# Modulated bidirectional gated recurrence, spatial gating and convolutional feed-forward trunk

A Trainium2 kernel in Tile, and a series of changes to it. Each change is traced through the code, then its result is given.

The kernel handles 2048 tokens in two halves of 1024 and splits the operands of its projections into a high and a low F32R part. `run_banks` walks a list of projection banks: each sums eight `k` steps in a PSUM tile of tag `pj` and hands it to a sink on the other engines. Side work sits in the queues `hg_q`, `bg_q` and `df_q` as generators that yield waits, and `later` delays single closures, so that it is issued between matmuls. Order comes from the dependences between tile accesses in issue order, from the slots of each tag, and from instructions passed to `pin`. Later phases apply the output projection, a second norm, the up projection, a convolution, the down projection and the final norm.

## The inputs

The reference program's inputs, by name, type and shape:

~~~text
x: float32 [1, 2048, 1024]
c: float32 [1, 1024]
ctx: float32 [1, 256, 1024]
c_ctx: float32 [1024]
w_ada: float32 [1, 1024, 6144]
b_ada: float32 [1, 6144]
norm_mix: float32 [1, 1024]
norm_ffn: float32 [1, 1024]
w_in: float32 [1, 1024, 3584]
lb_logits_fwd: float32 [1, 512]
lb_logits_bwd: float32 [1, 512]
hg_norm: float32 [1, 512]
sgu_norm_g: float32 [1, 512]
sgu_norm_b: float32 [1, 512]
w_spatial: float32 [1, 4, 128, 128]
b_spatial: float32 [1, 4, 128]
w_out: float32 [1, 1024, 1024]
w_up: float32 [1, 1024, 5632]
conv_w: float32 [1, 3, 3, 2816]
conv_b: float32 [1, 2816]
w_down: float32 [1, 2816, 1024]
norm_final: float32 [1024]
~~~

## The kernel

This version passes the check below. Parts that the changes do not touch are left out, as marked.

~~~python
from contextlib import ExitStack
import numpy as np
import concourse.bass as bass
from concourse import mybir
from concourse.masks import make_identity
from concourse._compat import with_exitstack
F32 = mybir.dt.float32
F32R = mybir.dt.float32r
BF16 = mybir.dt.bfloat16
U8 = mybir.dt.uint8
AF = mybir.ActivationFunctionType
ALU = mybir.AluOpType
PSUM = bass.MemoryType.PSUM
DRAM = bass.MemoryType.DRAM
P = 128
D = 1024
NK = D // P
SEQ = 2048
TH = SEQ // 2
NCH = TH // P
CTX = 256
HW = 512
NH = 4
FF = 2816
NF = FF // P
GW = 64
RH = TH // GW
EPS = 1e-6
LV = [1, 2, 4, 8, 16, 32, 64]
SB = 32
NB_ = LV.index(SB)
AL = 512
def level_masks():
# ... lines 34 to 40 left out
    return np.ascontiguousarray(np.stack(m, 1).reshape(P, 8 * P).astype(np.float32))
def view(t, off, dims):
    return bass.AP(t.tensor, t.offset + off, [list(t.ap[0])] + [list(d) for d in dims])
class Tensor:
    def __init__(self, engine):
        self.engine, self.t = engine, 0.0
# ... lines 47 to 59 left out
def tile_trunk(ctx, tc, x, c, cx, c_ctx, w_ada, b_ada, norm_mix, norm_ffn, w_in, hg_norm, sgu_g, sgu_b,
               w_sp, b_sp, w_out, w_up, conv_w, conv_b, w_down, norm_final, masks, out):
    nc = tc.nc
    V, S, G, T = nc.vector, nc.scalar, nc.gpsimd, Tensor(nc.tensor)
# ... lines 64 to 68 left out
    cst = ctx.enter_context(tc.tile_pool(name="cst", bufs=1))
    dr = ctx.enter_context(tc.tile_pool(name="dr", bufs=1, space=DRAM))
    ident = cst.tile([P, P], F32, name="ident")
    make_identity(nc, ident)
    ones = cst.tile([P, P], F32, name="ones")
    G.memset(ones, 1.0)
    vec = cst.tile([P, 50], F32, name="vec")
    taps = cst.tile([P, 9 * NF], F32, name="taps")
    mhalf = cst.tile([P, 8], F32, name="mhalf")
    G.memset(mhalf, -0.5)
    nmix, nffn, hgn, sgg, sgb, cvb = (vec[:, 0:8], vec[:, 8:16], vec[:, 16:20], vec[:, 20:24], vec[:, 24:28], vec[:, 28:50])
    a1 = cst.tile([P, 2, 8], F32, name="a1")
    s1 = cst.tile([P, 2, 8], F32, name="s1")
    a2 = cst.tile([P, 8], F32, name="a2")
    s2 = cst.tile([P, 8], F32, name="s2")
    cs2 = cst.tile([P, 8, 2], F32, name="cs2")
    g_d = dr.tile([2, D], F32, name="g_d")
    oT_d = [dr.tile([P, NK, TH], F32, name=f"oT{hh}") for hh in range(2)]
    xh_d = dr.tile([P, NK, TH], F32, name="xh_d")
    xl_d = dr.tile([P, NK, TH], F32, name="xl_d")
    wo_d = dr.tile([P, NK, 2, D], F32, name="wo_d")
    wd_d = [dr.tile([P, 2, D], F32, name=f"wd{j}") for j in range(NF // 2)]
    xn_d = [dr.tile([P, D], F32, name=f"xn{i}") for i in range(2 * NCH)]
    def rstd(pool, ss, n, scale, bias=EPS, keep=lambda i: i):
        r = pool.tile([P, 8], F32, tag="rs", name="rs", bufs=2)
        keep(G.tensor_scalar(out=r[:, :n], in0=ss, scalar1=scale, scalar2=bias, op0=ALU.mult, op1=ALU.add))
        r2 = pool.tile([P, 8], F32, tag="rs2", name="rs2", bufs=4)
        G.tensor_tensor(out=r2[:, :n], in0=r[:, :n], in1=mhalf[:, :n], op=ALU.pow)
        return r2
    def split(hi, lo, raw, eng=None, keep=lambda i: i):
        keep(S.copy(hi, raw))
        (eng or G).tensor_sub(lo, raw, hi.bitcast(F32))
    def mm3(ps, lhi, llo, rhi, rlo, first, last):
# ... lines 102 to 107 left out
        def add(self, g):
            self.tasks.append(g)
        def later(self, fn, wait):
            self.soon.append((T.t + wait, fn))
# ... lines 112 to 127 left out
        def drain(self):
            while self.tasks:
                self.step()
        def flush(self):
            while self.soon:
                todo, self.soon = self.soon, []
                for _, fn in todo:
                    fn()
# ... lines 136 to 141 left out
    with es1:
        ps = es1.enter_context(tc.tile_pool(name="ps1", bufs=1, space=PSUM, reuse_waits="tile"))
        p1 = es1.enter_context(tc.tile_pool(name="p1", bufs=1, reuse_waits="tile"))
        pm = es1.enter_context(tc.tile_pool(name="pm", bufs=1, reuse_waits="tile"))
        pk = esk.enter_context(tc.tile_pool(name="pk", bufs=1, side="right", reuse_waits="tile"))
        ph = esh.enter_context(tc.tile_pool(name="ph", bufs=1, side="right", reuse_waits="tile"))
        wa = [p1.tile([P, NK, TH], F32, tag=t, name="wa", align_bytes=AL) for t in ("xl", "xh")]
        wsT = pm.tile([P, NH, P], F32, name="wsT")
        rh = pm.tile([P, NH, P], F32, name="rh")
        msk = pm.tile([P, NB_, SB], U8, name="msk")
        hf = [pm.tile([P, P], F32, name=f"hf{h}") for h in range(NH)]
        hb = [pm.tile([P, P], F32, name=f"hb{h}") for h in range(NH)]
        tb0 = [pm.tile([P, NCH], F32, name=f"tb0_{h}") for h in range(NH)]
        def bank(tag):
            return ps.tile([P, 512], F32, tag=tag, name=tag, bufs={"pj": 3, "sc": 2, "mi": 3}[tag])
        raws, turn = {"w": [0, 1, 2], "b": [1, 2]}, {"w": 0, "b": 0}
        def raw_tile(use="b"):
            turn[use] += 1
            return p1.tile([P, D], F32, tag=f"raw{raws[use][(turn[use] - 1) % len(raws[use])]}", name="raw")
        w_raw, w_free = {}, [0, 1]
        def load_raw(key):
            raw = raw_tile("w").rearrange("p (k c) -> p k c", c=P)
            ld(raw, w_in[:, key[0]:key[0] + P].rearrange("(k p) c -> p k c", p=P))
            w_raw[key] = raw
        w_late = []
        def split_w(key, late=False):
            if key not in w_raw:
                load_raw(key)
            raw, at = w_raw[key], w_free.pop(0)
            hi = p1.tile([P, NK, P], F32R, tag=f"whi{at}", name="whi", align_bytes=AL)
            lo = p1.tile([P, NK, P], F32R, tag=f"wlo{at}", name="wlo", align_bytes=AL)
            S.copy(hi, raw)
            def low():
                i = V.tensor_sub(lo, raw, hi.bitcast(F32))
                if late:
                    pin(i)
                del w_raw[key]
            w_late.append(low)
            if not late:
                split_low()
            return hi, lo, at
        def split_low():
            while w_late:
                w_late.pop(0)()
        def put(dst, src, wait=2.5):
            hg_q.later(lambda: pin(st(dst, src)), wait)
        def x_sums():
            return pm.tile([P, 8], F32, tag="xss", name="xss", bufs=2)
        def x_square(xs, ss, i0=0, keep=pin):
            for i, xt in enumerate(xs):
                jk = pm.tile([P, D], BF16, tag="acc", name="xjk")
                keep(S.activation(jk, xt, AF.Square, accum_out=ss[:, i0 + i:i0 + i + 1]))
        def x_scale(xs, ss, keep=pin):
            r = rstd(pm, ss[:, :len(xs)], len(xs), 1.0 / D, keep=keep)
            for i, xt in enumerate(xs):
                keep(V.tensor_scalar(out=xt, in0=xt, scalar1=r[:, i:i + 1], scalar2=None, op0=ALU.mult))
        def modulate(fl, pt, which, k, eng):
            if eng is S:
                S.activation(fl, pt, AF.Identity, bias=s1[:, which, k:k + 1], scale=a1[:, which, k:k + 1])
# ... lines 201 to 203 left out
        def x_mod(pt, k, hi, lo, n, eng):
            fl = pm.tile([P, 512], F32, tag="sig", name="xfl", bufs=2)
# ... lines 206 to 209 left out
        cc = pm.tile([P, 2, 8], F32, name="cc")
        ld(cc[:, 0, :], c[0].rearrange("(p k) -> p k", k=8))
        ld(cc[:, 1, :], c_ctx.rearrange("(p k) -> p k", k=8))
        sg = pm.tile([P, 2, 8], F32, name="sg")
# ... lines 214 to 217 left out
        acc = ph.tile([P, 2, 512], F32, tag="S", name="acc")
        cw = ph.tile([P, 8 * SB + 34], F32, tag="qs", name="cw")
# ... lines 220 to 234 left out
        def ada_copy(g):
            S.copy(acc[:, g % 2, :], pa.pop(g))
        def ada_columns(g):
            pv = bank("pj")
            for j in range(4):
                T.matmul(pv[:, 2 * j:2 * j + 2], acc[:, g % 2, j * P:(j + 1) * P], sel, start=True, stop=True)
            sl = slice(4 * (g % 2), 4 * (g % 2) + 4)
            cols = view(pv, 0, [[1, 2], [2, 4]])
            if g < 2:
                V.tensor_add(s1[:, :, sl], cols, view(bcol, 4 * g, [[0, 2], [1, 4]]))
            else:
                V.tensor_mul(a1[:, :, sl], cols, view(nmix, 4 * (g % 2), [[0, 2], [1, 4]]))
                V.tensor_add(a1[:, :, sl], a1[:, :, sl], view(nb, 4 * (g % 2), [[0, 2], [1, 4]]))
# ... lines 248 to 251 left out
        chl = pk.tile([P, NK, CTX], F32R, tag="F", name="ch", align_bytes=AL)
        cll = ph.tile([P, NK, CTX], F32R, tag="Q", name="cl", align_bytes=AL)
        def ctx_mods(k0):
            fls = [pm.tile([P, 512], F32, tag="sig", name="xfl", bufs=2) for i in range(2)]
            def part(i, n, eng):
                modulate(fls[i][:, n * CTX:(n + 1) * CTX], pct[k0 // 2 + i][:, n * CTX:(n + 1) * CTX], 1, k0 + 2 * i + n, eng)
            def hi(i):
                S.copy(chl[:, k0 + 2 * i:k0 + 2 * i + 2, :], fls[i].rearrange("p (k c) -> p k c", c=CTX))
            def lo(i):
                k = slice(k0 + 2 * i, k0 + 2 * i + 2)
                V.tensor_sub(cll[:, k, :], fls[i].rearrange("p (k c) -> p k c", c=CTX), chl[:, k, :].bitcast(F32))
            part(0, 0, V)
            part(0, 1, S)
            hi(0)
            part(1, 0, V)
            part(1, 1, S)
            lo(0)
            hi(1)
            lo(1)
        def key_tile(tag, shape=(P, TH), dtype=F32, name="K"):
            return pk.tile(list(shape), dtype, tag=tag, name=name, bufs=3 if tag == "M" else 2, align_bytes=AL)
        xg = [ph.tile([P, D], F32, tag="vt", name="xg", bufs=2) for i in range(2)]
        xg += [ph.tile([P, D], F32, tag="sgt", name="xg"), key_tile("R", name="xg")]
        x_rows = [x[i * P:(i + 1) * P, :] for i in range(2 * NCH)]
        with tc.manual_schedule():
# ... lines 277 to 279 left out
            vr = pm.tile([66, P], F32, tag="gu", name="vr", bufs=2)
# ... lines 281 to 323 left out
            opened[0, 0] = bank("pj")
            w_products(opened[0, 0][:, :CTX], nxt[0, CTX], chl, cll, slice(0, CTX), 0, 4)
            nxt[HW, CTX] = split_w((HW, CTX))
            ada_products(1, 1)
            ada_copy(1)
            ada_columns(1)
            ctx_mods(4)
            xss = x_sums()
            x_square(xg[:2], xss, keep=lambda i: i)
        xl = p1.tile([P, NK, TH], F32R, tag="xl", name="xl", align_bytes=AL)
        xh = p1.tile([P, NK, TH], F32R, tag="xh", name="xh", align_bytes=AL)
        def x_first(g0, xs):
            for k in range(NK):
                pt = bank("mi")
                for i in range(4):
                    pin(T.transpose(pt[:, i * P:(i + 1) * P], xs[i][:, k * P:(k + 1) * P], ident))
                sl = slice(g0 * P, g0 * P + 512)
                x_mod(pt, k, xh[:, k, sl], xl[:, k, sl], 512, S if k % 2 else V)
                if k % 2:
                    yield 1.6
        done = set()
        def x_start():
            xs = [key_tile(t, name="xk") for t in "MMMR"]
            ss = x_sums()
            x_square(xg[2:], ss)
            yield 1.0
            x_scale(xg[:2], xss)
            for i in (0, 1):
                pin(ld(xs[i], x_rows[4 + i]))
            yield 1.0
            x_scale(xg[2:], ss)
            for i in (2, 3):
                pin(ld(xs[i], x_rows[4 + i]))
            yield 1.0
            ss2 = x_sums()
            for i, w in enumerate(x_first(0, xg)):
                if i in (1, 2):
                    x_square(xs[2 * i - 2:2 * i], ss2, 2 * i - 2)
                if i == 3:
                    x_scale(xs, ss2)
                yield w
            done.add("x0a")
            yield 3.0
            yield from x_first(4, xs)
            df_q.add(marked(misc(), "misc"))
        def x_second():
            xs = [key_tile("M", name="xk2") for i in range(2)]
            sps = [key_tile(t, (P, 2, 512), F32R, "sp") for t in "MR"]
            n = 0
            for g in range(0, NCH, 2):
                for i in range(2):
                    ld(xs[i], x_rows[NCH + g + i])
                yield 5.0
                ss = x_sums()
                x_square(xs, ss)
                yield 2.0
                x_scale(xs, ss)
                yield 2.5
                for k in range(0, NK, 2):
                    pt = bank("mi")
                    for kk in range(2):
                        for i in range(2):
                            o = kk * 256 + i * P
                            pin(T.transpose(pt[:, o:o + P], xs[i][:, (k + kk) * P:(k + kk + 1) * P], ident))
                    sp = sps[n % 2]
                    n += 1
                    for kk in range(2):
                        sl = slice(kk * 256, kk * 256 + 256)
                        x_mod(pt[:, sl], k + kk, sp[:, 0, sl], sp[:, 1, sl], 256, S)
                    for t, d in ((0, xh_d), (1, xl_d)):
                        st(d[:, k:k + 2, g * P:g * P + 256], sp[:, t, :].bitcast(F32).rearrange("p (k c) -> p k c", k=2))
                    yield 2.2
        def misc():
            mf = pm.tile([P, NB_, SB], F32, tag="gu", name="mf", bufs=2)
            for i in range(0, P, SB):
                ld(mf[i:i + SB], masks.rearrange("p (l j) -> p l j", j=P)[i:i + SB, :NB_, i:i + SB])
            V.tensor_copy(msk, mf)
            yield 1.0
            wsr = pm.tile([P, NH, P], F32, tag="nt", name="wsr", bufs=2)
            ld(wsr, w_sp[0].rearrange("h p q -> p h q"))
            bsb = pm.tile([P, NH, P], F32, tag="nt", name="bsb", bufs=2)
            ld(bsb, b_sp[0:1].broadcast_to([P, NH, P]))
            yield 5.0
            pv = bank("mi")
            for h in range(NH):
                T.transpose(pv[:, h * P:(h + 1) * P], wsr[:, h, :], ident)
            V.tensor_copy(wsT, pv.rearrange("p (h q) -> p h q", q=P))
            yield 2.5
            pv = bank("mi")
            for h in range(NH):
                T.matmul(pv[:, h * P:(h + 1) * P], ones, wsT[:, h, :], start=True, stop=True)
            for h in range(NH):
                V.scalar_tensor_tensor(out=rh[:, h, :], in0=pv[:, h * P:(h + 1) * P], scalar=sgb[:, h:h + 1],
                                       in1=bsb[:, h, :], op0=ALU.mult, op1=ALU.add)
            yield 0.0
        def conv_taps():
            cw = conv_w[0].rearrange("a b (f p) -> (a b f) p", p=P)
            for i in range(2):
                tr = raw_tile()[:99, :P]
                ld(tr, cw[i * 99:(i + 1) * 99, :])
                yield 5.0
                pv = bank("mi")
                T.transpose(pv[:, :99], tr, ident[:99, :99])
                V.tensor_copy(taps[:, i * 99:(i + 1) * 99], pv[:, :99])
        def level_update(arr, W, B, tot, kk):
            n = W // (2 * B)
            nb = W // B
            o = view(arr, 0, [[2 * B, n], [W + B, 2], [1, B]])
            if kk:
                t = view(tot, nb + 1, [[2, n], [-(nb + 1), 2], [0, B]])
            else:
                t = view(tot, 1, [[2, n], [nb - 1, 2], [0, B]])
            V.tensor_mul(o, o, t)
        def next_tot(tot, W, B):
            nb = W // B
            od = B in (1, 4, 16, 64)
            t2 = ph.tile([P, 2 * (W // (2 if od else 4))], F32, tag=f"T{int(od)}", name="tot")
            t2 = t2[:, :nb].rearrange("p (d n) -> p d n", d=2)
            pin(V.tensor_mul(t2, tot[:, :, 0::2], tot[:, :, 1::2]))
            return t2
        def run_banks(banks, peek=None):
            keys = [(b[0], b[2]) for b in banks]
            tail = [(peek, 512)] if peek is not None else []
            for i, (col, n0, n, sink, pre) in enumerate(banks):
                if pre is not None:
                    pre()
                up = list(dict.fromkeys(keys[i:] + tail))
                split_low()
                for key in up[:2]:
                    if key not in nxt:
                        nxt[key] = split_w(key, raws["w"] == [0] and key != up[0])
                if len(up) > 2 and up[2] not in w_raw and up[2] not in nxt and any(k[1] == CTX for k in up[:3]):
                    load_raw(up[2])
                hi, lo, at = nxt[keys[i]]
                hiT, loT = (chl, cll) if n == CTX else (xh, xl)
                sl = slice(n0, n0 + n)
                k0 = 4 if (i, n0) in opened else 0
                pj = opened.pop((i, n0)) if k0 else bank("pj")
                for k in range(k0, NK):
                    if k and n == 512:
                        slot()
                        if k == 3:
                            split_low()
                        if k == 6 and len(up) > 2 and up[2] not in nxt and not w_raw:
                            load_raw(up[2])
                    w_products(pj[:, :n], (hi, lo), hiT, loT, sl, k, k + 1)
                sink()(n0, n, pj[:, :n])
                slot()
                if keys[i] not in keys[i + 1:]:
                    w_free.append(nxt.pop(keys[i])[2])
        def tile_banks(col, sink, W=TH, pre=None):
            return [(col, n0, min(512, W), sink, pre if n0 == 0 else None) for n0 in range(0, W, 512)]
        def sink_gate(F, K, d_t, d_k):
            def f(n0, n, pj):
                S.activation(F[:, d_t, n0:n0 + n], pj, AF.Sigmoid)
                S.activation(K[:, d_k, n0:n0 + n], pj, AF.Sigmoid, scale=-1.0)
            return f
# ... lines 481 to 503 left out
        def sink_v(vt):
            def f(n0, n, pj):
                vc = pm.tile([P, 512], F32, tag="vv", name="vv", bufs=2)
                S.copy(vc[:, :n], pj)
                def g():
                    pt = bank("mi")
                    for i in range(n // P):
                        T.transpose(pt[:, i * P:(i + 1) * P], vc[:, i * P:(i + 1) * P], ident)
                    S.copy(vt[:, n0:n0 + n], pt[:, :n])
                hg_q.later(g, 2.2)
            return f
        def ctx_state(h, F, K, vt):
            tot = F
            for B in LV:
                level_update(K, CTX, B, tot, True)
                tot = next_tot(tot, CTX, B)
                if B in (2, 8):
                    yield 1.5
            yield 4.0
            pt = bank("mi")
            for d in range(2):
                for i in range(2):
                    o = (2 * d + i) * P
                    T.transpose(pt[:, o:o + P], K[:, d, i * P:(i + 1) * P], ident)
            kt = ph.tile([P, 512], F32, tag="on", name="ckt", bufs=2)
            S.copy(kt, pt)
            yield 2.0
            pd = bank("mi")
            for d in range(2):
                for i in range(2):
                    o = (2 * d + i) * P
                    T.matmul(pd[:, o:o + P], kt[:, o:o + P], vt[:, i * P:(i + 1) * P], start=True, stop=True)
            for d, dst in ((0, hf[h]), (1, hb[h])):
                a, b = (0, 1) if d == 0 else (1, 0)
                t = ph.tile([P, P], F32, tag="cdh", name="cdh", bufs=2)
                S.copy(t, pd[:, (2 * d + a) * P:(2 * d + a + 1) * P])
                V.scalar_tensor_tensor(out=dst, in0=t, scalar=tot[:, 1 - d, b:b + 1],
                                       in1=pd[:, (2 * d + b) * P:(2 * d + b + 1) * P], op0=ALU.mult, op1=ALU.add)
            yield 0.0
        def need(q, what):
            while what not in done:
                if hg_q.soon:
                    hg_q.flush()
                    continue
                assert q.tasks
                q.step()
        def marked(g, what):
            yield from g
            done.add(what)
        cS = ph.tile([P, 4, CTX], F32, tag="S", name="cS")
        cf = ph.tile([P, NCH + 1, P], F32, tag="fs", name="cf")
        cb = ph.tile([P, NCH + 1, P], F32, tag="bst", name="cb")
        sets = [(cS[:, 0:2, :], cS[:, 2:4, :], view(cb, 0, [[1, CTX]])),
                (view(cf, 0, [[CTX, 2], [1, CTX]]), view(cf, 2 * CTX, [[CTX, 2], [1, CTX]]), view(cb, CTX, [[1, CTX]]))]
        bg_q.add(marked(x_start(), "x0b"))
        bg_q.add(marked(x_second(), "x1"))
        banks = []
        for h in range(NH):
            F, K, vt = sets[h % 2]
            def pre(h=h):
                if h >= 2:
                    need(hg_q, ("ctx", h - 2))
                if h >= 2:
                    add_ctx(h - 1)
            banks += tile_banks(0 * HW + h * P, lambda F=F, K=K: sink_gate(F, K, 1, 0), CTX, pre)
            banks += tile_banks(1 * HW + h * P, lambda F=F, K=K: sink_gate(F, K, 0, 1), CTX)
            banks += tile_banks(2 * HW + h * P, lambda vt=vt: sink_v(vt), CTX)
        ctx_banks = banks
        def add_ctx(h):
            hg_q.add(marked(ctx_state(h, *sets[h % 2]), ("ctx", h)))
        qb_d = [dr.tile([P, TH], F32, name=f"qb{h}") for h in range(NH)]
        op_d = [dr.tile([P, TH], F32, name=f"op{h}") for h in range(NH)]
        dh_d = [dr.tile([P, TH], F32, name=f"dh{h}") for h in range(NH)]
        sg_d = [dr.tile([P, TH], F32, name=f"sg{h}") for h in range(NH)]
        def sgu(hh, h):
            z, u = {}, {}
            def both(n0):
                if n0 in z and n0 in u:
                    zt = z.pop(n0)
                    G.tensor_mul(zt, zt, u.pop(n0))
                    put(oT_d[hh][:, 4 + h, n0:n0 + 512], zt, 4.0)
            def su(n0, n, pj):
                u[n0] = pm.tile([P, 512], F32, tag="gu", name="gu", bufs=2)
                S.activation(u[n0], pj, AF.Gelu)
                both(n0)
            def sv(n0, n, pj):
                gv = pm.tile([P, 512], F32, tag="vv", name="gv", bufs=2)
                S.activation(gv, pj, AF.Gelu)
                def ln():
                    pt = bank("mi")
                    for i in range(4):
                        T.transpose(pt[:, i * P:(i + 1) * P], gv[:, i * P:(i + 1) * P], ident)
                    bs = pm.tile([P, 4, 6], F32, tag="bs", name="bs", bufs=2)
                    mv = pm.tile([P, 4, 2], F32, tag="mv", name="mv", bufs=2)
                    for i in range(4):
                        V.bn_stats(out=bs[:, i, :], in_=pt[:, i * P:(i + 1) * P])
                        V.bn_aggr(out=mv[:, i, :], in_=bs[:, i, :])
                    r = rstd(pm, mv[:, :, 1], 4, 1.0)
                    nt = pm.tile([P, 512], F32, tag="nt", name="nt", bufs=2)
                    def rows():
                        nm = pm.tile([P, 4], F32, tag="nm", name="nm", bufs=2)
                        V.scalar_tensor_tensor(out=nm, in0=mv[:, :, 0], scalar=-1.0, in1=r[:, :4], op0=ALU.mult, op1=ALU.mult)
                        for i in range(4):
                            S.activation(nt[:, i * P:(i + 1) * P], pt[:, i * P:(i + 1) * P], AF.Identity,
                                         bias=nm[:, i:i + 1], scale=r[:, i:i + 1])
                    def mix():
                        pz = bank("mi")
                        for i in range(4):
                            T.matmul(pz[:, i * P:(i + 1) * P], nt[:, i * P:(i + 1) * P], wsT[:, h, :],
                                     start=True, stop=True)
                        V.scalar_tensor_tensor(out=nt.rearrange("p (c q) -> p c q", q=P),
                                               in0=pz.rearrange("p (c q) -> p c q", q=P), scalar=sgg[:, h:h + 1],
                                               in1=view(rh, h * P, [[0, 4], [1, P]]), op0=ALU.mult, op1=ALU.add)
                        z[n0] = nt
                        both(n0)
                    hg_q.later(rows, 3.4)
                    hg_q.later(mix, 7.0)
                hg_q.later(ln, 4.6)
            return su, sv
        def o_out(hh, h, g0, o, sg, what):
            ss = ph.tile([P, 4], F32, tag="oss", name="oss", bufs=4)
            for i in range(4):
                jk = ph.tile([P, P], BF16, tag="ojk", name="ojk", bufs=2)
                S.activation(jk, o[:, i * P:(i + 1) * P], AF.Square, accum_out=ss[:, i:i + 1])
            r = rstd(ph, ss, 4, 1.0 / P)
            def scaled():
                on = ph.tile([P, 512], F32, tag="on", name="on", bufs=2)
                V.tensor_mul(on.rearrange("p (c q) -> p c q", q=P), o.rearrange("p (c q) -> p c q", q=P),
                             view(r, 0, [[1, 4], [0, P]]))
                def gated():
                    pt = bank("mi")
                    for i in range(4):
                        T.transpose(pt[:, i * P:(i + 1) * P], on[:, i * P:(i + 1) * P], ident)
                    ot = pm.tile([P, 512], F32, tag="ot", name="ot", bufs=2)
                    V.scalar_tensor_tensor(out=ot, in0=pt, scalar=hgn[:, h:h + 1], in1=sg()[:, g0:g0 + 512],
                                           op0=ALU.mult, op1=ALU.mult)
                    put(oT_d[hh][:, h, g0:g0 + 512], ot, 2.0)
                    if g0:
                        done.add(what)
                hg_q.later(gated, 2.6)
            hg_q.later(scaled, 3.2)
# ... lines 645 to 657 left out
        def hg(hh, h, its):
            F, (M, R), qs = its["F"], its["K"], its["qs"]
            kd = ph.tile([P, TH], F32, tag="T1", name="kd")
            V.tensor_add(kd, M, R)
            Q = ph.tile([P, 2, TH], F32, tag="Q", name="Q", align_bytes=AL)
# ... lines 663 to 665 left out
            near = ph.tile([P, NCH, SB], F32, tag="near", name="near")
            def scores(key, query, w, across, dims):
                pb = bank("sc")[:, :NCH * w].rearrange("p (c t) -> p c t", t=w)
                for c in range(NCH):
# ... lines 670 to 682 left out
            for l, B in enumerate(LV):
                if B == SB:
                    if hh and h:
                        need(df_q, (0, h - 1, "gated"))
                    sc = ph.tile([P, NCH, P], F32, tag="S", name="sc")
# ... lines 688 to 700 left out
                M = level_keys(M, R, B, tot)
# ... lines 702 to 721 left out
            fs = ph.tile([P, NCH + 1, P], F32, tag="fs", name="fs")
            bs_ = ph.tile([P, NCH + 1, P], F32, tag="bst", name="bs_")
# ... lines 724 to 739 left out
            for g in range(0, NCH, 4):
# ... lines 741 to 751 left out
                else:
                    ot = pm.tile([P, 512], F32, tag="ot", name="op", bufs=2)
# ... lines 754 to 758 left out
        def deferred(h):
            Qb = key_tile("M", name="Qb")
            op = ph.tile([P, TH], F32, tag="S", name="op")
            bs2 = ph.tile([P, NCH + 1, P], F32, tag="bst", name="bs2")
            sg = ph.tile([P, NCH + 1, P], F32, tag="fs", name="sg0")[:, :NCH, :].rearrange("p c t -> p (c t)")
# ... lines 764 to 786 left out
        def wo_early(tags):
            if tags == "F":
                t = pk.tile([P, 2, D], F32R, tag="F", name="wo", align_bytes=AL)
# ... lines 790 to 792 left out
        def ada_blocks():
# ... lines 794 to 802 left out
            def open_sum(e):
                if e < 8:
                    accs.append(pm.tile([P, 512], F32, tag="acc", name="acc"))
# ... lines 806 to 811 left out
            for n, (e, k) in enumerate(todo):
                wt, acc = wts.pop(0), accs[0]
                for i in range(2):
                    pin(V.scalar_tensor_tensor(out=acc, in0=wt[:, i, :], scalar=cs2[:, k + i, 0:1], in1=acc,
                                               op0=ALU.mult, op1=ALU.add))
                yield 2.2
                load(n + 2)
# ... lines 819 to 821 left out
                yield 1.6
# ... lines 823 to 825 left out
                if e in (0, 1, 6, 7):
                    T.matmul(pa[:1, :], ones[:, :1], acc, start=True, stop=True)
                    gr = pm.tile([P, 512], F32, tag="ot", name="gr", bufs=2)
# ... lines 829 to 841 left out
        def w_down_ops():
            todo = [(j, slice(n * 512, n * 512 + 512)) for n in range(2) for j in range(NF // 2)]
            raw_, g = [], None
            def load(i):
                if i < len(todo):
                    j, cl = todo[i]
                    raw_.append(raw_tile().rearrange("p (a c) -> p a c", a=2))
                    pin(ld(raw_[-1], w_down[2 * j * P:2 * (j + 1) * P, cl].rearrange("(a p) c -> p a c", p=P)))
            load(0)
            load(1)
            for i, (j, cl) in enumerate(todo):
                if j == 0:
                    g = pm.tile([P, 512], F32, tag="acc", name="g2")
                    pin(ld(g, g_d[1:2, cl].broadcast_to([P, 512])))
                    yield 4.0
                raw = raw_.pop(0)
                pin(V.tensor_mul(raw, raw, view(g, 0, [[0, 2], [1, 512]])))
                yield 3.4
                pin(st(wd_d[j][:, :, cl], raw))
                yield 3.4
                load(i + 2)
                yield 1.8
        def w_out_ops():
            todo = [(k, slice(n * 512, n * 512 + 512)) for n in range(2) for k in range(NK)]
            raw_, g = [], None
            def load(i):
                if i < len(todo):
                    k, cl = todo[i]
                    raw_.append(raw_tile())
                    pin(ld(raw_[-1][:, :512], w_out[k * P:(k + 1) * P, cl]))
            load(0)
            load(1)
            for i, (k, cl) in enumerate(todo):
                if k == 0:
                    g = pm.tile([P, 512], F32, tag="acc", name="g1")
# ... lines 877 to 889 left out
        def silu(dst, scale):
            def f(n0, n, pj):
                t = pm.tile([P, 512], F32, tag="sig", name="sig", bufs=2)
# ... lines 893 to 895 left out
        def head(hh, h):
# ... lines 897 to 899 left out
            def pre_s():
# ... lines 901 to 904 left out
                t["sgt"] = ph.tile([P, TH], F32, tag="sgt", name="sgt")
            def pre_v():
                if before[0] >= 0:
                    need(hg_q, (*before, "end"))
                t["vt"] = ph.tile([P, TH], F32, tag="vt", name="vt", bufs=2)
            def pre_q():
                if prev[0] >= 0:
                    need(hg_q, (*prev, "diag"))
                t["qs"] = ph.tile([P, TH], F32, tag="qs", name="qs")
            def pre_g():
# ... lines 915 to 923 left out
                t["F"] = pk.tile([P, 2, TH], F32, tag="F", name="F", align_bytes=AL)
                t["K"] = [key_tile("M"), key_tile("R")]
            def post():
                hg_q.add(marked(hg(hh, h, t), (hh, h, "end")))
            ff = tile_banks(0 * HW + h * P, lambda: sink_gate_x(t["F"], t["K"], 0), TH, pre_g)
# ... lines 929 to 939 left out
            return {"g": tile_banks(4 * HW + h * P, sink_g, TH, pre_s),
                    "t": tile_banks(2 * HW + h * P, lambda: sink_v(t["vt"]), TH, pre_v),
                    "q": tile_banks(3 * HW + h * P, lambda: silu(t["qs"], float(P) ** -0.5), TH, pre_q),
                    "b": [ff[0], fb[0], ff[1], fb[1]]}, post
        def sgu_banks(hh, h):
            t = {}
            def pre():
                need(df_q, "misc")
                t["s"] = sgu(hh, h)
            cu, cv = 5 * HW + h * P, 6 * HW + h * P
            return tile_banks(cv, lambda: t["s"][1], TH, pre) + tile_banks(cu, lambda: t["s"][0])
        def with_post(banks, post):
            col, n0, n, sink, pre = banks[0]
            def both():
# ... lines 954 to 958 left out
        def part(hh, name):
            h = int(name[1])
            if name[0] in "uv":
                if (hh, h, "s") not in made:
                    made[hh, h, "s"] = sgu_banks(hh, h)
                return made[hh, h, "s"][:2] if name[0] == "v" else made[hh, h, "s"][2:]
            if (hh, h) not in made:
                made[hh, h], posts[hh, h] = head(hh, h)
            return made[hh, h][name[0]]
        def sequence(hh, names, post):
            out_ = []
            for name in names.split():
                two = [part(hh, n) for n in name.split("+")]
                out_ += with_post([b_ for pair in zip(*two) for b_ in pair], post)
                last = name == "q0" if name[1] == "0" and hh else name[0] == "b"
                post = posts[hh, int(name[1])] if last else lambda: None
            return out_, post
        xa = part(0, "g0")
        xa = [(xa[0][0], 0, 512, xa[0][3], lambda p=xa[0][4]: (need(bg_q, "x0a"), add_ctx(0), p())),
              (xa[1][0], 512, 512, xa[1][3], lambda: need(bg_q, "x0b"))]
        parts = {"c": ctx_banks, "g": xa, "v": part(0, "t0"), "q": part(0, "q0"), "s": part(0, "v0") + part(0, "u0"),
                 "t": part(0, "v1") + part(0, "u1")}
        seq = []
        for item in "c c c c c c g c g v c v q c q s c s s c s t c t t t".split():
            seq.append(parts[item].pop(0))
        assert not any(parts.values())
        rest, post = sequence(0, "b0 g1 t1 q1 b1 g2 t2 q2 b2 g3 t3 q3 v2 b3 u2 v3+u3", lambda: add_ctx(NH - 1))
        seq += rest
        run_banks(seq, 0)
        for q in range(0, TH, 512):
# ... lines 989 to 993 left out
        def open_wo():
            while hg_q.tasks or df_q.tasks:
                hg_q.flush()
                (hg_q if hg_q.tasks else df_q).step()
            hg_q.flush()
            bg_q.drain()
            hg_q.flush()
            esh.close()
            pw = esw.enter_context(tc.tile_pool(name="pw", bufs=1, side="right", reuse_waits="tile"))
            first_o.append(lambda: pw.tile([P, 2, NK, P], F32R, tag="o", name="o", align_bytes=AL))
            early = len(wo)
            def load():
                raw = raw_tile().rearrange("p (k c) -> p k c", c=P)
                ld(raw, oT_d[0][:, :, 0:P])
                wo_early("MM")
                for k in range(early + 1, NK):
                    t = pw.tile([P, 1 if k == early + 1 else 2, D], F32R, name=f"wo{k}", align_bytes=AL)
                    wo_load(t[:, 0, :], key_tile("R", dtype=F32R, name="wo") if k == early + 1 else t[:, 1, :])
                yield 17.0
                o = first_o[0]()
                split(o[:, 0], o[:, 1], raw, V, pin)
                first_o.append(o)
                yield 0.0
            bg_q.add(load())
        i = len(seq) - 4
        pre0 = seq[i][4]
        def wo_hook():
            if pre0 is not None:
                pre0()
            nxt[seq[-1][0], 512] = split_w((seq[-1][0], 512))
            open_wo()
        seq[i] = (*seq[i][:4], wo_hook)
        run_banks(seq)
        bg_q.drain()
        hg_q.flush()
    esx, esp = ExitStack(), ExitStack()
    pb = ctx.enter_context(tc.tile_pool(name="pb", bufs=1, reuse_waits="tile"))
    px = esx.enter_context(tc.tile_pool(name="px", bufs=1, reuse_waits="tile"))
    ps2 = esp.enter_context(tc.tile_pool(name="ps2", bufs=1, space=PSUM, reuse_waits="tile"))
    NR = 4
    xah = pb.tile([P, NR, 4, 512], F32R, tag="xah", name="xah", align_bytes=AL)
    xal = pb.tile([P, NR - 1, 4, 512], F32R, tag="xal", name="xal", align_bytes=AL)
    def ubank():
        return ps2.tile([P, 512], F32, tag="up", name="up", bufs=4)
    def dbank():
        return ps2.tile([P, 2, 512], F32, tag="dn", name="dn", bufs=2)
    def a_tiles():
        return tuple(px.tile([P, 4, P], F32R, tag=w, name=w, bufs=4, align_bytes=AL) for w in ("Ah", "Al"))
    def v_tile():
        return px.tile([P, TH + GW], F32, tag="cv", name="cv", bufs=3)
    def c_tile():
        return px.tile([P, NK, P], F32R, tag="fl", name="fl", bufs=2, align_bytes=AL)
    def raw_tile2(j):
        return px.tile([P, 4, 2 * P], F32, tag=f"raw{j}", name="raw")
    class Unit:
# ... lines 1049 to 1057 left out
        def load(self):
            for k in range(2):
                self.load_half(k)
        def prep(self, i):
# ... lines 1062 to 1065 left out
            if i == 1:
                self.s2 = (c_tile()[:, :4, :].bitcast(F32) if self.slots[0] == 1 else
                           px.tile([P, 4, P], F32, tag="s1", name="s2"))
# ... lines 1069 to 1090 left out
    LOOK = 3
# ... lines 1092 to 1096 left out
    yd = [dr.tile([P, 2, 7, 4, 512], F32, name=f"yd{hh}") for hh in range(2)]
# ... lines 1098 to 1102 left out
    with tc.tile_pool(name="po", bufs=1, reuse_waits="tile") as po:
        def second_norm(hh, g0, xs, ss, bank_, first, step):
# ... lines 1105 to 1109 left out
            for k in range(4):
# ... lines 1111 to 1124 left out
                hi = px.tile([P, 7, P], F32R, tag="yst", name="yst", bufs=2, align_bytes=AL)
# ... lines 1126 to 1142 left out
        def split_o(t, raw):
            o = po.tile([P, 2, NK, P], F32R, tag="o", name="o", align_bytes=AL) if t % 2 else first_o[0]()
# ... lines 1145 to 1154 left out
        for t, (hh, g) in enumerate(tiles):
            if g % 2 == 0:
                ss = px.tile([P, 2], F32, tag="ss", name="ss", bufs=2)
# ... lines 1158 to 1192 left out
    gs_d = [dr.tile([P, 2, GW], F32, name=f"gs{f}") for f in range(NF)]
    as_d = [dr.tile([P, GW], F32, name=f"as{f}") for f in range(NF)]
    m_d = [dr.tile([P, SEQ], F32, name=f"m{f}") for f in range(NF)]
    pf = esx.enter_context(tc.tile_pool(name="pf", bufs=1, reuse_waits="tile"))
    B = [[xah[:, i] if i < NR else None, xal[:, i] if i < NR - 1 else None] for i in range(7)]
    far = [(i, w) for i in range(7) for w in range(2) if B[i][w] is None]
    yfar = pf.tile([P, len(far), 4, 512], F32R, name="yfar", align_bytes=AL)
# ... lines 1200 to 1205 left out
    RW = GW + 2
    gp = [pf.tile([P, RH + 2, RW], F32, name=f"gp{i}") for i in range(4)]
# ... lines 1208 to 1253 left out
    def conv_step():
# ... lines 1255 to 1264 left out
        return False
    def need(which, key):
        while key not in which:
            if not conv_step():
                if not back:
                    put_stores(len(prods))
                back.pop(0)
                out_v[0] -= 1
# ... lines 1273 to 1286 left out
    def after(u, i, p):
        hh, f, kind = u.hh, u.f, u.kind
        if i == 0:
            t = pf.tile([P, 2 * 512], F32, tag="keep", name="keep", bufs=2)
# ... lines 1291 to 1325 left out
    NJ = NF // 2
# ... lines 1327 to 1345 left out
    NP = len(prods)
# ... lines 1347 to 1349 left out
        def load(n=n):
            t = raw_tile2((3, 0, 1)[n]).rearrange("p a b -> p (a b)")
            ld(t, a_src(0, 0, n))
            early[n] = t
        raw_at[pos[len(units) - u, i]] = load
    assert max(n for n, (u, i) in enumerate(prods) if i < NR) == NP - 6
    for n, (u, i) in enumerate(prods):
# ... lines 1357 to 1367 left out
        if n == 12:
            edges = px.tile([P, 7, P], F32R, tag="yst", name="edges", bufs=2, align_bytes=AL).bitcast(F32)
# ... lines 1370 to 1382 left out
        if n in (NP - 4, NP - 3):
            j = n - NP + 4
            if j == 0:
                mhl = pb.tile([P, 3, 2, TH], F32R, tag="xal", name="mhl", align_bytes=AL)
# ... lines 1387 to 1393 left out
    ps3 = ctx.enter_context(tc.tile_pool(name="ps3", bufs=1, space=PSUM, reuse_waits="tile"))
    def banks():
        t = [ps3.tile([P, 512], F32, tag="dn", name="dn", bufs=8) for i in range(NCH)]
        return t[4:] + t[:4]
# ... lines 1398 to 1402 left out
    pd_ = ctx.enter_context(tc.tile_pool(name="pd", bufs=1, reuse_waits="tile"))
    sT = pb.tile([P, NR * 4 * 512], F32, tag="xah", name="sT", align_bytes=AL)
    sS = pd_.tile([P, NJ, TH], F32, tag="sS", name="sS", align_bytes=AL)
    odd = [pd_.tile([P, 2, 512], F32, name=f"odd{i}") for i in range(NCH)]
    even = [pd_.tile([P, 2, 512], F32, name=f"even{i}") for i in range(NCH)]
    nf = pd_.tile([P, D], F32, name="nf")
    thl = pd_.tile([P, 6, 512], F32R, name="thl", align_bytes=AL)
    nw = [0]
    ra, rb = {}, {}
    def mr():
        return pd_.tile([P, TH], F32, tag="mr", name="mr", bufs=4)
# ... lines 1414 to 1455 left out
    def prepare(n):
# ... lines 1457 to 1464 left out
        S_, T_ = sS[:, j, :], sTj(j)
# ... lines 1466 to 1475 left out
    def square(t, ss, scale=1.0):
        jk = pd_.tile([P, D], BF16, tag="jk", name="jk")
# ... lines 1478 to 1484 left out
    def odd_rows(i):
        o = odd[i]
        pin(V.tensor_add(flat(o), flat(o), xts.pop(i)))
        odd_ss[i] = pd_.tile([P, 3], F32, name=f"oss{i}")
# ... lines 1489 to 1509 left out
    def sums_behind(q, i):
# ... lines 1511 to 1527 left out
        elif q == 5:
            def f():
                ss = pd_.tile([P, 2], F32, name=f"ess{i}")
# ... lines 1531 to 1555 left out
    NB = 4
    for n in range(3, 7 * NJ - NB):
# ... lines 1558 to 1564 left out
        if n == 6 * NJ:
            tail = pd_.tile([P, NJ * TH], F32R, tag="sS", name="tail", align_bytes=AL)
# ... lines 1567 to 1590 left out
_INS = ["x", "c", "ctx", "c_ctx", "w_ada", "b_ada", "norm_mix", "norm_ffn", "w_in", "hg_norm", "sgu_norm_g", "sgu_norm_b",
        "w_spatial", "b_spatial", "w_out", "w_up", "conv_w", "conv_b", "w_down", "norm_final"]
def kernel(**inputs):
# ... lines 1594 to 1599 left out
    args = [nc.dram_tensor(n, a.shape, mybir.dt.from_np(a.dtype), kind="ExternalInput").ap() for n, a in arrays.items()]
    out = nc.dram_tensor("out_0_dram", (1, SEQ, D), F32, kind="ExternalOutput").ap()
# ... lines 1602 to 1606 left out
~~~

## The check

Each version is built for the chip and then run in the instruction-level simulator with its race detector on. The run must end, and the outputs must be finite and agree with the reference within bounds. A version can fail by a data race (a PSUM bank conflict among them), a semaphore race, a deadlock, NaN or inf, wrong values, a read of memory that it has not written, or a refusal by the build. The simulator fills memory that was never written with NaN and refuses most reads of bytes that still belong to an earlier tile. Tile gives a tile its slot at its first write; tiles of one tag take their slots in the order in which the code first writes them, while other ready work may be reordered; a deadlock over slots is found when the kernel is built.

## Change 1, to the kernel above

~~~diff
--- before.py
+++ after.py
@@ -344,18 +344,14 @@
         done = set()
         def x_start():
             xs = [key_tile(t, name="xk") for t in "MMMR"]
-            ss = x_sums()
-            x_square(xg[2:], ss)
-            yield 1.0
-            x_scale(xg[:2], xss)
-            for i in (0, 1):
-                pin(ld(xs[i], x_rows[4 + i]))
-            yield 1.0
-            x_scale(xg[2:], ss)
-            for i in (2, 3):
-                pin(ld(xs[i], x_rows[4 + i]))
-            yield 1.0
-            ss2 = x_sums()
+            ss, ss2 = x_sums(), x_sums()
+            for q in range(2):
+                x_square(xg[2 * q:2 * q + 2], ss, 2 * q)
+                for i in range(2 * q, 2 * q + 2):
+                    pin(ld(xs[i], x_rows[4 + i]))
+                if q:
+                    x_scale(xg, ss)
+                yield 2.0
             for i, w in enumerate(x_first(0, xg)):
                 if i in (1, 2):
                     x_square(xs[2 * i - 2:2 * i], ss2, 2 * i - 2)
@@ -373,12 +369,11 @@
             for g in range(0, NCH, 2):
                 for i in range(2):
                     ld(xs[i], x_rows[NCH + g + i])
-                yield 5.0
+                yield 6.0
                 ss = x_sums()
                 x_square(xs, ss)
-                yield 2.0
                 x_scale(xs, ss)
-                yield 2.5
+                yield 6.0
                 for k in range(0, NK, 2):
                     pt = bank("mi")
                     for kk in range(2):
@@ -563,14 +558,14 @@
             def pre(h=h):
                 if h >= 2:
                     need(hg_q, ("ctx", h - 2))
-                if h >= 2:
-                    add_ctx(h - 1)
+                if h:
+                    hg_q.add(marked(ctx_state(h - 1, *sets[(h - 1) % 2]), ("ctx", h - 1)))
             banks += tile_banks(0 * HW + h * P, lambda F=F, K=K: sink_gate(F, K, 1, 0), CTX, pre)
             banks += tile_banks(1 * HW + h * P, lambda F=F, K=K: sink_gate(F, K, 0, 1), CTX)
             banks += tile_banks(2 * HW + h * P, lambda vt=vt: sink_v(vt), CTX)
         ctx_banks = banks
-        def add_ctx(h):
-            hg_q.add(marked(ctx_state(h, *sets[h % 2]), ("ctx", h)))
+        def ctx_last():
+            hg_q.add(marked(ctx_state(NH - 1, *sets[1]), ("ctx", NH - 1)))
         qb_d = [dr.tile([P, TH], F32, name=f"qb{h}") for h in range(NH)]
         op_d = [dr.tile([P, TH], F32, name=f"op{h}") for h in range(NH)]
         dh_d = [dr.tile([P, TH], F32, name=f"dh{h}") for h in range(NH)]
@@ -974,7 +969,7 @@
                 post = posts[hh, int(name[1])] if last else lambda: None
             return out_, post
         xa = part(0, "g0")
-        xa = [(xa[0][0], 0, 512, xa[0][3], lambda p=xa[0][4]: (need(bg_q, "x0a"), add_ctx(0), p())),
+        xa = [(xa[0][0], 0, 512, xa[0][3], lambda p=xa[0][4]: (need(bg_q, "x0a"), p())),
               (xa[1][0], 512, 512, xa[1][3], lambda: need(bg_q, "x0b"))]
         parts = {"c": ctx_banks, "g": xa, "v": part(0, "t0"), "q": part(0, "q0"), "s": part(0, "v0") + part(0, "u0"),
                  "t": part(0, "v1") + part(0, "u1")}
@@ -982,7 +977,7 @@
         for item in "c c c c c c g c g v c v q c q s c s s c s t c t t t".split():
             seq.append(parts[item].pop(0))
         assert not any(parts.values())
-        rest, post = sequence(0, "b0 g1 t1 q1 b1 g2 t2 q2 b2 g3 t3 q3 v2 b3 u2 v3+u3", lambda: add_ctx(NH - 1))
+        rest, post = sequence(0, "b0 g1 t1 q1 b1 g2 t2 q2 b2 g3 t3 q3 v2 b3 u2 v3+u3", ctx_last)
         seq += rest
         run_banks(seq, 0)
         for q in range(0, TH, 512):
~~~

The change gathers the sums of squares of all four `xg` tiles in one `ss`, scales them together, adjusts the waits in `x_second`, and queues each `ctx_state` but the last as the next context head starts. Two things are to be checked: whether each `ctx_state` reads `vt` only after `sink_v`'s delayed transposes have written it, and whether all four `ss` columns are written before `x_scale` reads them.

`sink_v` ends a head's third context bank with `hg_q.later(g, 2.2)`, and `g` fills all 256 columns of `vt` through `S.copy(vt[:, n0:n0 + n], pt[:, :n])`. `pre` of head `h` adds `ctx_state` for head `h - 1` at the next context bank, after that sink; `ctx_last` follows the whole interleaved list. The generator yields 1.5, 1.5, 4.0 and 2.0, 9.0 in all, before `T.matmul` reads `vt`. Where `need` forces it, `hg_q.flush()` runs before `q.step()`. So `g` is issued first and the matmul waits for its data. Heads 2 and 3 rewrite a set only behind `need(hg_q, ("ctx", h - 2))`.

`x_square` writes column `i0 + i`. With `i0` equal to `2 * q`, the two passes write columns 0, 1 and then 2, 3. `x_scale(xg, ss)` stands under `if q:`, behind the second pass, and its `rstd` reads `ss[:, :4]`: four columns, all written by earlier code. Tag `xss` has two slots, and the code up to the end of `x_start` makes four tiles of it, but the early `xss` has no reader left, so its slot returns once its two squares end.

Verdict: it passes the check.

Result: the version passed the check.

## Change 2, to the kernel above

~~~diff
--- before.py
+++ after.py
@@ -373,12 +373,11 @@
             for g in range(0, NCH, 2):
                 for i in range(2):
                     ld(xs[i], x_rows[NCH + g + i])
-                yield 5.0
+                yield 6.0
                 ss = x_sums()
                 x_square(xs, ss)
-                yield 2.0
                 x_scale(xs, ss)
-                yield 2.5
+                yield 6.0
                 for k in range(0, NK, 2):
                     pt = bank("mi")
                     for kk in range(2):
@@ -553,24 +552,26 @@
         cS = ph.tile([P, 4, CTX], F32, tag="S", name="cS")
         cf = ph.tile([P, NCH + 1, P], F32, tag="fs", name="cf")
         cb = ph.tile([P, NCH + 1, P], F32, tag="bst", name="cb")
-        sets = [(cS[:, 0:2, :], cS[:, 2:4, :], view(cb, 0, [[1, CTX]])),
+        cx_ = ph.tile([P, 2, 2, CTX], F32, tag="T1", name="cx_")
+        cn = ph.tile([P, CTX], F32, tag="near", name="cn")
+        sets = [(cx_[:, 0], cx_[:, 1], cn), (cS[:, 0:2, :], cS[:, 2:4, :], view(cb, 0, [[1, CTX]])),
                 (view(cf, 0, [[CTX, 2], [1, CTX]]), view(cf, 2 * CTX, [[CTX, 2], [1, CTX]]), view(cb, CTX, [[1, CTX]]))]
         bg_q.add(marked(x_start(), "x0b"))
         bg_q.add(marked(x_second(), "x1"))
         banks = []
         for h in range(NH):
-            F, K, vt = sets[h % 2]
+            F, K, vt = sets[h % 3]
             def pre(h=h):
-                if h >= 2:
-                    need(hg_q, ("ctx", h - 2))
-                if h >= 2:
-                    add_ctx(h - 1)
+                if h == 3:
+                    need(hg_q, ("ctx", 0))
+                for i in (0, 1) if h == 2 else (2,) if h == 3 else ():
+                    hg_q.add(marked(ctx_state(i, *sets[i]), ("ctx", i)))
             banks += tile_banks(0 * HW + h * P, lambda F=F, K=K: sink_gate(F, K, 1, 0), CTX, pre)
             banks += tile_banks(1 * HW + h * P, lambda F=F, K=K: sink_gate(F, K, 0, 1), CTX)
             banks += tile_banks(2 * HW + h * P, lambda vt=vt: sink_v(vt), CTX)
         ctx_banks = banks
-        def add_ctx(h):
-            hg_q.add(marked(ctx_state(h, *sets[h % 2]), ("ctx", h)))
+        def ctx_last():
+            hg_q.add(marked(ctx_state(NH - 1, *sets[0]), ("ctx", NH - 1)))
         qb_d = [dr.tile([P, TH], F32, name=f"qb{h}") for h in range(NH)]
         op_d = [dr.tile([P, TH], F32, name=f"op{h}") for h in range(NH)]
         dh_d = [dr.tile([P, TH], F32, name=f"dh{h}") for h in range(NH)]
@@ -974,15 +975,15 @@
                 post = posts[hh, int(name[1])] if last else lambda: None
             return out_, post
         xa = part(0, "g0")
-        xa = [(xa[0][0], 0, 512, xa[0][3], lambda p=xa[0][4]: (need(bg_q, "x0a"), add_ctx(0), p())),
+        xa = [(xa[0][0], 0, 512, xa[0][3], lambda p=xa[0][4]: (need(bg_q, "x0a"), p())),
               (xa[1][0], 512, 512, xa[1][3], lambda: need(bg_q, "x0b"))]
         parts = {"c": ctx_banks, "g": xa, "v": part(0, "t0"), "q": part(0, "q0"), "s": part(0, "v0") + part(0, "u0"),
                  "t": part(0, "v1") + part(0, "u1")}
         seq = []
-        for item in "c c c c c c g c g v c v q c q s c s s c s t c t t t".split():
+        for item in "c c c c c c c c g c g v c v q c q s c s s s t t t t".split():
             seq.append(parts[item].pop(0))
         assert not any(parts.values())
-        rest, post = sequence(0, "b0 g1 t1 q1 b1 g2 t2 q2 b2 g3 t3 q3 v2 b3 u2 v3+u3", lambda: add_ctx(NH - 1))
+        rest, post = sequence(0, "b0 g1 t1 q1 b1 g2 t2 q2 b2 g3 t3 q3 v2 b3 u2 v3+u3", ctx_last)
         seq += rest
         run_banks(seq, 0)
         for q in range(0, TH, 512):
@@ -1024,6 +1025,7 @@
             open_wo()
         seq[i] = (*seq[i][:4], wo_hook)
         run_banks(seq)
+        print('%8.1f phase end'%T.t)
         bg_q.drain()
         hg_q.flush()
     esx, esp = ExitStack(), ExitStack()
~~~

The change adds a third context buffer set, `cx_` under tag `T1` and `cn` under `near`, and requeues the `ctx_state` tasks and banks to suit. Two things are to be checked: whether `next_tot`'s `T1` tiles and `cx_` can each hold the tag's slot for as long as `ctx_state` uses them, and whether `ctx_state` for head 0 finishes before head 3 rewrites its set.

Pool `ph` has `bufs=1`, and `cx_` uses tag `T1` without a `bufs` of its own, so there is one slot. `cx_` takes it when head 0's `sink_gate` first writes `F` and `K`, which are `cx_[:, 0]` and `cx_[:, 1]`. In `ctx_state` for head 0 the loop starts from `tot = F`. For `B` equal to 1, `od` is true, so `next_tot` makes its tile under `T1` and issues `pin(V.tensor_mul(t2, tot[:, :, 0::2], tot[:, :, 1::2]))`.

That multiply needs the slot to write `t2`. The slot returns only after the last access to `cx_`, and this multiply is itself such an access, as are the updates of `K` for `B` from 2 to 64, which need `t2`. With one slot and two tiles live together, the circle is closed.

Head 3 takes `sets[0]`, since 3 % 3 is 0. Its `pre` calls `need(hg_q, ("ctx", 0))`, and `marked` enters that key only after the generator ends, so the issue order holds. It frees no slot, and the build stops on `T1`.

Verdict: it deadlocks.

Result: the version deadlocked.

~~~text
DeadlockException: Deadlock detected!
Tile tot_673 (needed by I-674, InstTensorTensor from kernel.py::441) is waiting for a slot of tag 'T1' of pool 'ph' (bufs=1); all of that tag's slots are held by cx__346.
Tile xk2_908 (needed by I-912, InstDMACopy from kernel.py::375) is waiting for a slot of tag 'M' of pool 'pk' (bufs=3); all of that tag's slots are held by xk_378, xk_379, xk_380.
Tile raw_1210 (needed by I-1211, InstDMACopy from kernel.py::164) is waiting for a slot of tag 'raw2' of pool 'p1' (bufs=1); all of that tag's slots are held by raw_918.
Tile whi_980 (needed by I-982, InstTensorCopy from kernel.py::173) is waiting for a slot of tag 'whi0' of pool 'p1' (bufs=1); all of that tag's slots are held by whi_704.
[cut]
~~~

## Change 3, on top of change 1

~~~diff
--- before.py
+++ after.py
@@ -328,8 +328,6 @@
             ada_copy(1)
             ada_columns(1)
             ctx_mods(4)
-            xss = x_sums()
-            x_square(xg[:2], xss, keep=lambda i: i)
         xl = p1.tile([P, NK, TH], F32R, tag="xl", name="xl", align_bytes=AL)
         xh = p1.tile([P, NK, TH], F32R, tag="xh", name="xh", align_bytes=AL)
         def x_first(g0, xs):
@@ -361,7 +359,6 @@
             done.add("x0a")
             yield 3.0
             yield from x_first(4, xs)
-            df_q.add(marked(misc(), "misc"))
         def x_second():
             xs = [key_tile("M", name="xk2") for i in range(2)]
             sps = [key_tile(t, (P, 2, 512), F32R, "sp") for t in "MR"]
@@ -446,7 +443,7 @@
                 split_low()
                 for key in up[:2]:
                     if key not in nxt:
-                        nxt[key] = split_w(key, raws["w"] == [0] and key != up[0])
+                        nxt[key] = split_w(key, n == 512 and key != up[0])
                 if len(up) > 2 and up[2] not in w_raw and up[2] not in nxt and any(k[1] == CTX for k in up[:3]):
                     load_raw(up[2])
                 hi, lo, at = nxt[keys[i]]
@@ -512,9 +509,7 @@
             for B in LV:
                 level_update(K, CTX, B, tot, True)
                 tot = next_tot(tot, CTX, B)
-                if B in (2, 8):
-                    yield 1.5
-            yield 4.0
+            yield 9.5
             pt = bank("mi")
             for d in range(2):
                 for i in range(2):
@@ -551,6 +546,7 @@
         sets = [(cS[:, 0:2, :], cS[:, 2:4, :], view(cb, 0, [[1, CTX]])),
                 (view(cf, 0, [[CTX, 2], [1, CTX]]), view(cf, 2 * CTX, [[CTX, 2], [1, CTX]]), view(cb, CTX, [[1, CTX]]))]
         bg_q.add(marked(x_start(), "x0b"))
+        bg_q.add(marked(misc(), "misc"))
         bg_q.add(marked(x_second(), "x1"))
         banks = []
         for h in range(NH):
@@ -559,7 +555,8 @@
                 if h >= 2:
                     need(hg_q, ("ctx", h - 2))
                 if h:
-                    hg_q.add(marked(ctx_state(h - 1, *sets[(h - 1) % 2]), ("ctx", h - 1)))
+                    F, K, vt = sets[(h - 1) % 2]
+                    hg_q.add(marked(ctx_state(h - 1, F, K, vt), ("ctx", h - 1)))
             banks += tile_banks(0 * HW + h * P, lambda F=F, K=K: sink_gate(F, K, 1, 0), CTX, pre)
             banks += tile_banks(1 * HW + h * P, lambda F=F, K=K: sink_gate(F, K, 0, 1), CTX)
             banks += tile_banks(2 * HW + h * P, lambda vt=vt: sink_v(vt), CTX)
@@ -616,7 +613,7 @@
                 hg_q.later(ln, 4.6)
             return su, sv
         def o_out(hh, h, g0, o, sg, what):
-            ss = ph.tile([P, 4], F32, tag="oss", name="oss", bufs=4)
+            ss = ph.tile([P, 4], F32, tag="oss", name="oss", bufs=2)
             for i in range(4):
                 jk = ph.tile([P, P], BF16, tag="ojk", name="ojk", bufs=2)
                 S.activation(jk, o[:, i * P:(i + 1) * P], AF.Square, accum_out=ss[:, i:i + 1])
@@ -939,7 +936,7 @@
         def sgu_banks(hh, h):
             t = {}
             def pre():
-                need(df_q, "misc")
+                need(bg_q, "misc")
                 t["s"] = sgu(hh, h)
             cu, cv = 5 * HW + h * P, 6 * HW + h * P
             return tile_banks(cv, lambda: t["s"][1], TH, pre) + tile_banks(cu, lambda: t["s"][0])
~~~

The change drops the early `x_square`, queues `misc` in `bg_q`, makes splits late for 512-column banks, merges waits in `ctx_state`, and gives `oss` two buffers. Two things are to be checked: whether each late `low` reads its `raw` and writes `lo` before `raw`'s reuse and `w_products`' read, and whether `misc` is issued in full before `sgu` uses `wsT` and `rh`.

`split_w` copies `hi` and puts `low` in `w_late`. A late one stays there until `split_low()`, which `run_banks` calls at the start of every bank and, for `n == 512`, at `k == 3`. Only `up[1]` can be late; `up[0]`, the key multiplied in this bank, is split at once if it is not yet in `nxt`. So `low` is issued before the bank whose `w_products` reads its `lo`. `low` also deletes its key, so the load at `k == 6`, guarded by `not w_raw`, comes after it. The load of `up[2]` near context banks takes the next of three raw tags. Any reuse of a raw slot waits for all its readers, `low` included.

`bg_q` receives `marked(misc(), "misc")` before `run_banks` starts. `pre` of the first bank of part `v0` calls `need(bg_q, "misc")`, and `marked` adds that key only after `misc` has issued the copy into `wsT` and the four writes of `rh`. `mix`, which reads both, is queued by `ln`, which a later sink queues. The removed `xss` had no reader, and each `oss` tile is freed by its own `rstd`.

Verdict: it passes the check.

Result: the version passed the check.
